# Modulated norm, convolution, chunked attention, gating and product-key expert layer

A Trainium2 kernel in raw Bass, and a series of changes to it. Each change is traced through the code, then its result is given.

Five engine programs run side by side and are ordered only by semaphores: SP and the Pool queue load data, the PE multiplies, ScalarE applies functions and empties PSUM, and the DVE does the elementwise work. General product tiles rotate through PSUM banks 0 to 3 under `tile_done` and `bank_free`. The attention loop has `TB * PAIRS` = 16 steps: scores in banks 0 to 3, gate tiles in banks 4 and 5, transposed probabilities in bank 6, outputs in bank 7. Meanwhile the DVE's sums `macc`, stored inside `gates`, are turned into modulation columns by the PE's `modulation(q)`, partly in spare columns of bank 3. Later steps merge the gated projections, normalise again and run the product-key expert layer.

## The inputs

The reference program's inputs, by name, type and shape:

~~~text
x: float32 [1, 512, 1024]
c: float32 [1, 1024]
w_ada: float32 [1, 1024, 6144]
b_ada: float32 [1, 6144]
g_norm1: float32 [1, 1024]
w_in: float32 [1, 1024, 3840]
w_dw: float32 [1, 31, 512]
b_dw: float32 [1, 512]
ln_g: float32 [1, 512]
ln_b: float32 [1, 512]
w_conv_out: float32 [1, 512, 1024]
w_attn_out: float32 [1, 512, 1024]
attn_sinks: float32 [1, 8]
w_out: float32 [1, 1024, 1024]
g_norm2: float32 [1, 1024]
w_pq: float32 [1, 1024, 2048]
sub_keys: float32 [1, 8, 2, 128, 128]
peer_u: float32 [1, 16384, 1024]
peer_v: float32 [1, 16384, 1024]
g_final: float32 [1024]
~~~

## The kernel

This version passes the check below. Parts that the changes do not touch are left out, as marked.

~~~python
import math
import numpy as np
import concourse.bass as bass
from concourse import mybir
from contextlib import ExitStack
P = 128
D = 1024
T = 512
KT = D // P
TB = T // P
CT = 4
TAPS = 31
TAPS_BEFORE = 15
HEADS = 8
HD = 64
PAIRS = HEADS // 2
KEYS = 256
PH = 8
NK = 128
TOPK = 16
SLOTS = PH * TOPK
ROWBUF = 8
EPS = 1e-6
DB = TB - 1
DT = DB * P
XT = NK
HT = 32
PIECES = DT // HT
PRING = 3
EARLY = XT // 8
BODY = 16
LATE = BODY - BODY // 8
TURNS = XT // BODY
R_CONV, R_GATE, R_PROJ, R_WOUT, R_PQ, ROUNDS = 0, 1, 3, 4, 5, 7
MODS = 6
CAND = 65
N_RMS1 = 0
N_CONV = 1
N_QKV = N_CONV + 2 * CT
N_LN = N_QKV + 6
N_PROJ = N_LN + 2
N_WOUT = N_PROJ + 2 * KT - 4
N_RMS2 = N_WOUT + KT
N_PQ = N_RMS2 + 1
N_TOK = N_PQ + 2 * PH
N_G2 = N_TOK + 2 * TB + 2
N_LIST = N_G2 + 2
BANKS = 4
def build(nc, stream, wada, wqkv, skT, xT, cols, rows, biasd, identd, puT, pu, pv, gmat, hsave, out):
    f32, f32r, i32, u32 = mybir.dt.float32, mybir.dt.float32r, mybir.dt.int32, mybir.dt.uint32
    ALU, ACT, AX = mybir.AluOpType, mybir.ActivationFunctionType, mybir.AxisListType
    NEG = -3.0e38
    with ExitStack() as ctx:
        def sb(name, shape, dt=f32):
            return ctx.enter_context(nc.sbuf_tensor(name, shape, dt))
        def sem(name):
            return ctx.enter_context(nc.semaphore(name))
        big = sb("big", [P, 4 * D * 4])
        wring = big[:, 0:8 * D].rearrange("p (s j k c) -> p s j k c", s=4, j=2, k=KT)
        hT = big[:, 8 * D:12 * D].rearrange("p (k t) -> p k t", k=KT)
        nT = big[:, 12 * D:16 * D].rearrange("p (k t) -> p k t", k=KT)
        mid = sb("mid", [P, 6 * D])
        qkvw = mid[:, :].rearrange("p (j k c) -> p j k c", j=6, k=KT)
# ... lines 64 to 77 left out
        nsink = sb("nsink", [P, HEADS])
        attnT = sb("attnT", [P, PAIRS, T])
        att = sb("att", [P, 8 * T])
        vtok = att[:, 5 * T:6 * T].rearrange("p (b d) -> p b d", b=TB)
# ... lines 82 to 99 left out
        ssum = sb("ssum", [P, TB])
        sstd = sb("sstd", [P, TB])
        srstd = sb("srstd", [P, TB])
        front = ExitStack()
        gates = front.enter_context(nc.sbuf_tensor("gates", [P, 2 * KT, T], f32))
        PADT = T + TAPS - 1
        WORK = CT * PADT + CT * T + 2 * T + PAIRS * T + T
        W = front.enter_context(nc.sbuf_tensor("work", [P, WORK], f32))
        u = W[:, 0:CT * PADT].rearrange("p (m t) -> p m t", m=CT)
        o0 = CT * PADT
        y = W[:, o0:o0 + CT * T].rearrange("p (m t) -> p m t", m=CT)
        o0 += CT * T
        sg = W[:, o0:o0 + 2 * T].rearrange("p (m t) -> p m t", m=2)
        o0 += 2 * T
        qT = W[:, o0:o0 + PAIRS * T].rearrange("p (m t) -> p m t", m=PAIRS)
        o0 += PAIRS * T
        kT = W[:, o0:o0 + T]
        front.close()
        macc = gates[:, 2 * KT - 2 * MODS:2 * KT, :].rearrange("p (q a) t -> p q (a t)", q=MODS)
        xs = sb("xs", [P, 2, KT, DT], f32r)
        As = sb("As", [P, 2, 2, DT], f32r)
        Us = sb("Us", [P, 2, 2, D], f32r)
        Vs = sb("Vs", [P, 2, 2, D], f32r)
        b_ada, g1, g2 = colv[:, 0:48], colv[:, 48:56], colv[:, 56:64]
        b_dw, ln_g, ln_b = colv[:, 64:68], colv[:, 68:72], colv[:, 72:76]
        w_dw = colv[:, 76:76 + CT * TAPS].rearrange("p (m k) -> p m k", m=CT)
        ccol = colv[:, 200:208]
        gfin = rowv[:, HEADS:HEADS + D]
        Q = mid[:, :]
        qh = Q[:, 0:4 * T].rearrange("p (e s t) -> p e s t", e=2, s=2)
        sc = Q[:, 4 * T:4 * T + 2 * 8 * NK].rearrange("p (e r n) -> p e r n", e=2, r=8)
        o1 = 4 * T + 2 * 8 * NK
        sc2 = Q[:, o1:o1 + 8 * NK].rearrange("p (r n) -> p r n", r=8)
        o1 += 8 * NK
        cand, cand2 = (Q[:, o1 + e * 512:o1 + e * 512 + TB * CAND].rearrange("p (b n) -> p b n", b=TB) for e in range(2))
        hot = low[:, 2 * D:4 * D].rearrange("p (s b k a) -> p s b k a", s=2, b=TB, k=TOPK)
        A4 = attnT[:, :, :].rearrange("p m (b h k) -> p m b h k", h=PH, k=TOPK)
        bests, gw, isel, jsel = (A4[:, q] for q in range(4))
        eight = lambda o: att[:, o:o + TB * 2 * TOPK]
        vals, vidx = (eight(o).rearrange("p (b s k) -> p b s k", b=TB, s=2) for o in (0, 128))
        vidf = [eight(o).rearrange("p (b s k) -> p b s k", b=TB, s=2) for o in (256, 384)]
# ... lines 141 to 161 left out
        ps = ctx.enter_context(nc.psum_tensor("ps", [P, 8, 512], f32))
        PT_B, O_B = ps[:, 6, :], ps[:, 7, :]
        MOD = ps[:, 7, 0:MODS * KT]
        MOD2 = ps[:, 3, KEYS:KEYS + MODS * KT]
        small_here = sem("small_here")
        x_here = sem("x_here")
# ... lines 168 to 176 left out
        tile_done = sem("tile_done")
        bank_free = [sem(f"bank_free{b}") for b in range(BANKS)]
        mod_done = sem("mod_done")
        mod_ready = sem("mod_ready")
        sq_ready, sq_used = sem("sq_ready"), sem("sq_used")
# ... lines 182 to 214 left out
        def freed(eng, n):
            eng.wait_ge(bank_free[n % BANKS], n // BANKS + 1)
        block = ctx.enter_context(nc.Block())
        @block.sync
        def _(sp):
            sp.dma_start(colv[:, :], cols).then_inc(small_here, 16)
            def load_round(r, wait):
                for s in range(4):
                    if wait:
                        sp.wait_ge(pair_begun, r * 4 + s - 2)
                    sp.dma_start(wring[:, s, :, :, :].rearrange("p a b c -> p (a b c)"),
                                 stream[bass.ds(r * 4 + s, 1), :, :].rearrange("a p f -> (a p) f")
                                 ).then_inc(w_here[s], 16)
            def load_ada(g, wait):
                for e in range(4):
                    if wait:
                        sp.wait_ge(ada_used, g * 4 + e - 3)
                    sp.dma_start(aring[:, e, :], wada[bass.ds(g * 4 + e, 1), :, :].rearrange("a p f -> (a p) f")
                                 ).then_inc(ada_here[e], 16)
# ... lines 234 to 242 left out
            sp.dma_start(rowv[:, :], rows).then_inc(late_here, 16)
            sp.wait_ge(ada_used, MODS * KT)
            sp.dma_start(bias, biasd).then_inc(late_here, 16)
            sp.dma_start(skw, skT).then_inc(late_here, 16)
# ... lines 247 to 251 left out
            def load_u(n, e):
                sp.dma_start(uraw[:, e, :], puT[bass.ds(n, 1), :, :].rearrange("a p f -> (a p) f")
                             ).then_inc(u_here[e], 16)
            for n in range(2):
                load_u(n, n)
            def piece_to_dram(r, k):
                sp.wait_ge(g_taken, r * 24 + 8 * (k + 1) + 4)
                sp.dma_start(gmat[bass.ds(r * PRING + k, 1), :, :].rearrange("a p f -> (a p) f"),
                             piece[:, k, :, :].rearrange("p i t -> p (i t)")).then_inc(piece_out[k], 16)
# ... lines 261 to 266 left out
            def load_v(g, e):
                sp.wait_ge(vlo_ready, g * BODY + 2 * e + 2)
                sp.dma_start(vraw[:, e % 2, :, :],
                             pv[bass.ds((g * BODY + 2 * e) * P, 2 * P), :].rearrange("(a p) f -> p a f", p=P)
                             ).then_inc(v_here[e % 2], 16)
            def load_g(g, q):
                sp.wait_ge(a_ready, g * BODY + 4 * q + 4)
                sp.dma_start(graw[:, q % 2, :, :, :].rearrange("p h a t -> p h (a t)"),
                             gmat[:, :, bass.ds((g * BODY + 4 * q) * HT, 4 * HT)].rearrange("h p f -> p h f")
                             ).then_inc(g_here[q % 2], 16)
            def load_turn(g, last=False):
                i = 0
                for e in range(BODY // 2):
                    if e % 2 == 0:
                        load_g(g, e // 2)
                    load_v(g, e)
                    for _ in range(1 if e % 4 == 3 else 2):
                        if not (last and i >= LATE - 2):
                            sp.wait_ge(ulo_ready, g * LATE + i + 1)
                            load_u(g * LATE + (EARLY + 2 + i), i % 2)
                        i += 1
# ... lines 288 to 301 left out
        def _(pool):
# ... lines 303 to 313 left out
            STEPS = 9
# ... lines 315 to 318 left out
                    def pstep(ins):
                        n[0] += 1
                        ins.then_inc(pool_step, 1)
                        pool.wait_ge(pool_step, h2 * (2 * STEPS) + n[0])
                        nc.gpsimd.sem_inc(pool_turn, 1)
# ... lines 324 to 337 left out
            def rest_early(n, e):
                pool.wait_ge(uhi_ready, n + 1)
                nc.gpsimd.sem_inc(pool_turn, 1)
                nc.gpsimd.tensor_tensor(Us[:, e, 1, :], uraw[:, e, :], Us[:, e, 0, :].bitcast(f32), ALU.subtract
                                        ).then_inc(ulo_early, 1)
# ... lines 343 to 346 left out
            def fetch(table, k0, r0, wait):
                for s in range(ROWBUF):
                    if wait:
                        pool.wait_ge(row_used, k0 + (r0 - ROWBUF + s + 1))
                    nc.gpsimd.tensor_copy(islot[:, s:s + 1], eidx[:, bass.ds(k0 + s, 1)]).then_inc(slot_copied, 1)
                    pool.wait_ge(slot_copied, k0 + (r0 + s + 1))
                    nc.gpsimd.sem_inc(pool_turn, 1)
                    nc.gpsimd.indirect_dma_start(
                        out=row[:, s, :], out_offset=None, in_=table,
                        in_offset=bass.IndirectOffsetOnAxis(ap=islot[:, s:s + 1], axis=0)).then_inc(row_here[s], 16)
            pool.wait_ge(idx_ready, 1)
# ... lines 358 to 365 left out
        def _(pe):
            def bank(n):
                if n >= BANKS:
                    pe.wait_ge(bank_free[n % BANKS], n // BANKS)
                return ps[:, n % BANKS, :]
            def column_sums(n, sq0, count):
                o = bank(n)
                for k in range(count):
                    pe.wait_ge(sq_ready, sq0 + k + 1)
                    mm = nc.tensor.matmul(o, ones[:, :], sq[:, (sq0 + k) % 2, :], start=(k == 0), stop=(k == count - 1))
                    mm.then_inc(sq_used if k < count - 1 else tile_done, 1)
            def modulation(q):
                pe.wait_ge(macc_ready, q + 1)
                for c in range(KT):
                    mm = nc.tensor.matmul((MOD if q < 2 else MOD2)[:, q * KT + c:q * KT + c + 1], macc[:, q, c * P:(c + 1) * P], ones[:, 0:1],
                                          start=True, stop=True)
                return mm
            def product(o, lhs, rhs, count=KT, begins=False, need=None):
                for k in range(count):
                    if need is not None:
                        pe.wait_ge(n_ready, need + k + 1)
                    mm = nc.tensor.matmul(o, lhs(k), rhs(k), start=(k == 0), stop=(k == count - 1))
                    if begins and k == 0:
                        mm.then_inc(pair_begun, 1)
                return mm
            pe.wait_ge(consts, 1)
            column_sums(N_RMS1, 0, KT)
            modulation(0)
            modulation(1).then_inc(mod_done, 1)
            for s in range(4):
                pe.wait_ge(w_here[s], (R_CONV + 1) * 16)
                for j in range(2):
                    mm = product(bank(N_CONV + 2 * s + j), lambda k: wring[:, s, j, k, :], lambda k: nT[:, k, :], begins=j == 0,
                                 need=0 if s == 0 and j == 0 else None)
                    mm.then_inc(tile_done, 1)
            pe.wait_ge(qkvw_here, 16)
            for j in range(5):
                mm = product(bank(N_QKV + j), lambda k: qkvw[:, j, k, :], lambda k: nT[:, k, :])
                mm.then_inc(tile_done, 1)
            o = bank(N_QKV + 5)
            for b in range(TB):
                mm = product(o[:, b * P:(b + 1) * P], lambda k: nT[:, k, b * P:(b + 1) * P], lambda k: qkvw[:, 5, k, :])
            mm.then_inc(tile_done, 1)
            pe.wait_ge(mod_ready, 1)
            for j in range(2, 6):
                freed(pe, N_QKV + j)
            pe.wait_ge(late_here, 64)
            def att_scores(a):
                b, m = divmod(a, PAIRS)
                if a >= 2:
                    pe.wait_ge(s_biased, a - 1)
                if a % 2 and a // 2 + 1 in range(2, MODS):
                    q = a // 2 + 1
                    mm = modulation(q)
                    if q == MODS - 1:
                        mm.then_inc(mod_done, 1)
                k0, c0 = (0, P) if b == 0 else ((b - 1) * P, 0)
                for e in range(2):
                    mm = nc.tensor.matmul(ps[:, 2 * (a % 2) + e, c0:KEYS], qT[e * HD:(e + 1) * HD, m, b * P:(b + 1) * P],
                                          kT[e * HD:(e + 1) * HD, k0:(b + 1) * P], start=True, stop=True)
                mm.then_inc(s_done, 1)
            def gate_tile(a):
                s, j = a % 8 // 2, a % 2
                if j == 0:
                    pe.wait_ge(w_here[s], (a // 8 + R_GATE + 1) * 16)
                if a >= 2:
                    pe.wait_ge(gate_taken, a - 1)
                mm = product(ps[:, 4 + a % 2, :], lambda k: wring[:, s, j, k, :], lambda k: nT[:, k, :], begins=j == 0)
                mm.then_inc(gate_done, 1)
            def att_out(a):
                b, m = divmod(a, PAIRS)
                tiles = (1,) if b == 0 else (0, 1)
                pe.wait_ge(p_ready, a + 1)
                if a >= 1:
                    pe.wait_ge(pt_ready, a)
                for e in range(2):
                    for c in tiles:
                        mm = nc.tensor.transpose(PT_B[:, (2 * e + c) * P:(2 * e + c + 1) * P],
                                                 pexp[:, a % 2, e, c * P:(c + 1) * P], ident[:, :])
                mm.then_inc(pt_done, 1)
                if a + 2 < TB * PAIRS:
                    att_scores(a + 2)
                if a + 1 < TB * PAIRS:
                    gate_tile(a + 1)
                pe.wait_ge(pt_ready, a + 1)
                if m == 0 and b >= 1:
                    pe.wait_ge(o_ready, b)
                for e in range(2):
                    for c in tiles:
                        mm = nc.tensor.matmul(O_B[e * HD:(e + 1) * HD, m * P:(m + 1) * P],
                                              vtok[:, b - 1 + c, e * HD:(e + 1) * HD], ptsb[:, a % 2, 2 * e + c, :],
                                              start=(c == tiles[0]), stop=(c == 1))
                if m == PAIRS - 1:
                    mm.then_inc(o_done, 1)
            att_scores(0)
            att_scores(1)
            gate_tile(0)
            for a in range(TB * PAIRS):
                att_out(a)
            pe.wait_ge(s_biased, TB * PAIRS)
            pe.wait_ge(mod_ready, 2)
            o = bank(N_LN)
            pe.wait_ge(y_ready, CT)
            mm = product(o, lambda k: ones[:, :], lambda k: y[:, k, :], CT)
            mm.then_inc(tile_done, 1)
            def attn_projection(d):
                if d == 0:
                    pe.wait_ge(gate_taken, 2 * KT)
                    pe.wait_ge(o_ready, TB)
                if d % 2 == 0:
                    pe.wait_ge(w_here[d // 2], (R_PROJ + 1) * 16)
                mm = product(ps[:, 4 + d, :], lambda k: wring[:, d // 2, d % 2, CT + k, :], lambda k: attnT[:, k, :], CT)
                mm.then_inc(attn_projected, 1)
            attn_projection(0)
# ... lines 480 to 483 left out
            for s in range(4):
                if s >= 2:
                    pe.wait_ge(w_here[s], (R_PROJ + 1) * 16)
                for j in range(2):
                    d = 2 * s + j
                    n = N_PROJ + (d if d < 4 else 2 * d - 4)
                    mm = product(bank(n), lambda k: wring[:, s, j, k, :], lambda k: y[:, k, :], CT, begins=j == 0)
                    mm.then_inc(tile_done, 1)
                    if d >= 4:
                        mm = product(bank(n + 1), lambda k: wring[:, s, j, CT + k, :], lambda k: attnT[:, k, :], CT)
                        mm.then_inc(tile_done, 1)
            pe.wait_ge(merged, KT)
            for s in range(4):
                pe.wait_ge(w_here[s], (R_WOUT + 1) * 16)
                for j in range(2):
                    mm = product(bank(N_WOUT + 2 * s + j), lambda k: wring[:, s, j, k, :], lambda k: gates[:, k, :],
                                 begins=j == 0)
                    mm.then_inc(tile_done, 1)
            column_sums(N_RMS2, KT + CT, KT)
            for r in range(2):
                for s in range(4):
                    pe.wait_ge(w_here[s], (r + R_PQ + 1) * 16)
                    for j in range(2):
                        n0 = N_PQ + 2 * s + j
                        pe.wait_ge(bank_free[n0 % BANKS], r * 2 + n0 // BANKS)
                        mm = product(ps[:, n0 % BANKS, :], lambda k: wring[:, s, j, k, :], lambda k: nT[:, k, :],
                                     begins=j == 0, need=KT if r == s == j == 0 else None)
                        mm.then_inc(tile_done, 1)
                    pe.wait_ge(bank_free[(N_PQ + 2 * s) % BANKS], r * 2 + (N_PQ + 2 * s) // BANKS + 1)
                    pe.wait_ge(bank_free[(N_PQ + 2 * s + 1) % BANKS], r * 2 + (N_PQ + 2 * s + 1) // BANKS + 1)
                    pe.wait_ge(sc_ready, r * 4 + s + 1)
                    for b in range(TB):
                        for half in range(2):
                            mm = nc.tensor.matmul(
                                ps[:, 4 + b // 2, ((b % 2) * 2 + half) * NK:((b % 2) * 2 + half + 1) * NK],
                                qh[:, s % 2, half, b * P:(b + 1) * P],
                                skw[:, bass.ds(r * 8 + 2 * s + half, 1), :].rearrange("p a n -> p (a n)"),
                                start=True, stop=True)
                    mm.then_inc(sc_done, 1)
            for w in range(2 * TB + 2):
                b, half = divmod(w, 2)
                src, b = (hT, b) if b < TB else (nT, 0)
                o = bank(N_TOK + w)
                for q in range(4):
                    mm = nc.tensor.transpose(o[:, q * P:(q + 1) * P], src[:, 4 * half + q, b * P:(b + 1) * P],
# ... lines 529 to 547 left out
            def hidden(n, e, early=False):
                if early:
                    pe.wait_ge(ulo_early, n + 1)
                else:
                    pe.wait_ge(ulo_ready, n - (EARLY - 1))
                pe.wait_ge(gel_ready, n + 1)
                for k in range(KT):
                    hi, lo = (Us[:, e, w, k * P:(k + 1) * P] for w in range(2))
                    for a, b in ((hi, 0), (hi, 1), (lo, 0)):
                        mm = nc.tensor.matmul(ps[:, 6 + e, 0:DT], a, xs[:, b, k, :],
                                              start=(k == 0 and a is hi and b == 0), stop=(k == KT - 1 and a is lo))
                mm.then_inc(u_done, 1)
            pe.wait_ge(xlo_ready, KT)
# ... lines 561 to 571 left out
            def output(o, e, last=False):
                pe.wait_ge(alo_ready, o + (1 + 3))
                pe.wait_ge(vlo_ready, o + (1 + 4))
                for b in range(DB):
                    hi, lo = (As[:, e, w, b * P:(b + 1) * P] for w in range(2))
                    for a, w in ((hi, 0), (hi, 1), (lo, 0)):
                        for half in range(2):
                            mm = nc.tensor.matmul(ps[:, 2 * b + half, :], a, Vs[:, e, w, half * T:(half + 1) * T],
                                                  start=False, stop=(last and a is lo))
                mm.then_inc(v_done, 1)
            def dense_turn(g, last=False):
                for d in range(BODY):
                    nxt = d + 1
                    if nxt % 8 != 7 and not (last and nxt == BODY):
                        i = nxt - nxt // 8
                        hidden(g * LATE + (EARLY + i), i % 2)
                    output(g * BODY + d, d % 2, last and d == BODY - 1)
            hidden(EARLY, 0, True)
            pe.wait_ge(g_taken, PIECES * 8 + 4)
# ... lines 591 to 597 left out
        def _(act):
            f = nc.scalar.activation
            act.wait_ge(small_here, 16)
            f(cond[:, :], ccol, ACT.Silu).then_inc(cond_ready, 1)
            def squares(src, n0, used, count, need):
                for k in range(count):
                    need(k)
                    if k >= 2:
                        act.wait_ge(sq_used, used + k - 1)
                    f(sq[:, (n0 + k) % 2, :], src(k), ACT.Square).then_inc(sq_ready, 1)
            def root(n, count):
                act.wait_ge(tile_done, n + 1)
                f(std, ps[:, n % BANKS, :], ACT.Sqrt, bias=eps[:, 0:1], scale=1.0 / count
                  ).then_inc(bank_free[n % BANKS], 1)
            def modulate(stage, shift0):
                for k in range(KT):
                    act.wait_ge(scaled, stage * KT + k + 1)
                    f(nT[:, k, :], nT[:, k, :], ACT.Identity, scale=coef[:, stage, k:k + 1],
                      bias=mod[:, shift0 + k:shift0 + k + 1]).then_inc(n_ready, 1)
            act.wait_ge(x_here, 16)
            squares(lambda k: hT[:, k, :], 0, 0, KT, lambda k: None)
            act.wait_ge(consts, 3)
            root(N_RMS1, D)
            act.wait_ge(mod_ready, 1)
            modulate(0, 0)
            for m in range(CT):
                n = N_CONV + 2 * m + 1
                act.wait_ge(tile_done, n + 1)
                if m >= 2:
                    freed(act, n - 5)
                f(sg[:, m % 2, :], ps[:, n % BANKS, :], ACT.Sigmoid).then_inc(bank_free[n % BANKS], 1)
            for j in range(6):
                n = N_QKV + j
                act.wait_ge(tile_done, n + 1)
                dst = (qT[:, j, :] if j < 4 else kT[:, :] if j == 4 else
                       vtok[:, :, :].rearrange("p b d -> p (b d)"))
                f(dst, ps[:, n % BANKS, :], ACT.Copy, scale=HD ** -0.5 if j < 4 else 1.0
                  ).then_inc(bank_free[n % BANKS], 1)
            def att_evac(a):
                b = a // PAIRS
                act.wait_ge(pt_done, a + 1)
                s0 = P if b == 0 else 0
                view = lambda t: t.rearrange("p (e k) -> p e k", e=2)[:, :, s0:KEYS]
                f(view(ptsb[:, a % 2, :, :].rearrange("p c q -> p (c q)")), view(PT_B), ACT.Copy).then_inc(pt_ready, 1)
                if a % PAIRS == PAIRS - 1:
                    act.wait_ge(o_done, b + 1)
                    f(attnT[:, :, b * P:(b + 1) * P], O_B.rearrange("p (m q) -> p m q", m=PAIRS), ACT.Copy
                      ).then_inc(o_ready, 1)
            def gate_evac(a):
                act.wait_ge(gate_done, a + 1)
                f(gates[:, a, :], ps[:, 4 + a % 2, :], ACT.Copy).then_inc(gate_taken, 1)
            for a in range(TB * PAIRS):
                c0 = P if a < PAIRS else 0
                act.wait_ge(nmx_ready, a + 1)
                if a >= 2:
                    act.wait_ge(pt_done, a - 1)
                for e in range(2):
                    f(pexp[:, a % 2, e, c0:KEYS], ssb[:, a % 2, e, c0:KEYS], ACT.Exp, bias=nmx[:, a % 2, e:e + 1],
                      accum_out=rs[:, a % 2, e:e + 1])
                f(es[:, a % 2, :], mx[:, a % 2, :], ACT.Exp).then_inc(exp_done, 1)
                if a >= 1:
                    att_evac(a - 1)
                    gate_evac(a - 1)
            att_evac(TB * PAIRS - 1)
            gate_evac(TB * PAIRS - 1)
            squares(lambda k: y[:, k, :], KT, KT - 1, CT, lambda k: act.wait_ge(yc_ready, k + 1))
            root(N_LN + 1, CT * P)
            for m in range(CT):
                act.wait_ge(yn_ready, m + 1)
                f(y[:, m, :], y[:, m, :], ACT.Silu, scale=ln_g[:, m:m + 1], bias=ln_b[:, m:m + 1]).then_inc(silu_ready, 1)
            act.wait_ge(gate_taken, TB * PAIRS)
            for j in (0, 2, 1, 3):
                f(gates[:, 4 * j:4 * j + 4, :], gates[:, 4 * j:4 * j + 4, :], ACT.Sigmoid).then_inc(gates_ready, 1)
            squares(lambda k: hT[:, k, :], KT + CT, KT + CT - 2, KT, lambda k: freed(act, N_WOUT + k))
            root(N_RMS2, D)
            act.wait_ge(mod_ready, 3)
            modulate(1, 3 * KT)
            for k in range(KT):
                act.wait_ge(n_ready, KT + k + 1)
                f(xs[:, 0, k, :], nT[:, k, P:T], ACT.Copy).then_inc(xhi_ready, 1)
            nc.scalar.sem_inc(sc_ready, 1)
            nc.scalar.sem_inc(sc_free, 2)
            with act.Fori(0, PH // 2) as h2:
                h = h2 * 2
                for e in range(2):
                    for half in range(2):
                        n0 = N_PQ + 2 * e + half
                        act.wait_ge(tile_done, h * 2 + n0 + 1)
                        f(qh[:, e, half, :], ps[:, n0 % BANKS, :], ACT.Copy).then_inc(bank_free[n0 % BANKS], 1)
                    act.wait_ge(sc_done, h + e + 1)
                    act.wait_ge(sc_free, h + e + 1)
# ... lines 689 to 693 left out
            for w in range(2 * TB + 2):
                n = N_TOK + w
                act.wait_ge(tile_done, n + 1)
                dst, q = (h_out, w) if w < 2 * TB else (n_tok, w - 2 * TB)
                f(dst[:, q * T:(q + 1) * T], ps[:, n % BANKS, :], ACT.Copy).then_inc(bank_free[n % BANKS], 1)
            for half in range(2):
                n = N_G2 + half
                act.wait_ge(tile_done, n + 1)
                f(g2row[:, half * T:(half + 1) * T], ps[:, n % BANKS, :], ACT.Copy).then_inc(bank_free[n % BANKS], 1)
            for q in range(3):
                n = N_LIST + q
                act.wait_ge(tile_done, n + 1)
                f(lists[:, q, :], ps[:, n % BANKS, 0:DT], ACT.Copy).then_inc(bank_free[n % BANKS], 1)
            def round_u(n, e, g):
                act.wait_ge(u_here[e], g * 16 + 16)
                act.wait_ge(u_done, n + 1)
                f(Us[:, e, 0, :], uraw[:, e, :], ACT.Copy).then_inc(uhi_ready, 1)
# ... lines 711 to 768 left out
        def _(dve):
            v = nc.vector
            count = [0]
            def step(ins):
                count[0] += 1
                ins.then_inc(dve_step, 1)
            def settled():
                dve.wait_ge(dve_step, count[0])
            def scale_rows(stage, between=None):
                n = N_RMS2 if stage else N_RMS1
                freed(dve, n)
                step(v.reciprocal(rstd, std))
                settled()
                for k in range(KT):
                    if stage and k == 0:
                        dve.wait_ge(gate_done, 2 * KT)
                    v.tensor_tensor(nT[:, k, :], hT[:, k, :], rstd, ALU.mult).then_inc(scaled, 1)
                    if between and k == 3:
                        between()
            def take_mod(done, c0, c1):
                dve.wait_ge(mod_done, done)
                return v.tensor_tensor(mod[:, c0:c1], (MOD if done == 1 else MOD2)[:, c0:c1], b_ada[:, c0:c1], ALU.add)
            dve.wait_ge(cond_ready, 1)
            def modulation(q):
                for k in range(KT):
                    dve.wait_ge(ada_here[k % 4], 16 * (2 * q + k // 4 + 1))
                    if k == 0:
                        i = v.tensor_scalar(macc[:, q, :], aring[:, k % 4, :], cond[:, k:k + 1], None, ALU.mult)
                    else:
                        dve.wait_ge(ada_used, q * KT + k)
                        i = v.scalar_tensor_tensor(macc[:, q, :], aring[:, k % 4, :], cond[:, k:k + 1],
                                                   macc[:, q, :], ALU.mult, ALU.add)
                    if k < KT - 1:
                        i.then_inc(ada_used, 1)
                    else:
                        i.then_inc(macc_ready, 1)
                        dve.wait_ge(macc_ready, q + 1)
                        v.sem_inc(ada_used, 1)
            def first_coefficients():
                step(take_mod(1, 0, 2 * KT))
                settled()
                v.scalar_tensor_tensor(coef[:, 0, :], mod[:, KT:2 * KT], 1.0, g1, ALU.add, ALU.mult
                                       ).then_inc(mod_ready, 1)
# ... lines 812 to 816 left out
            for m in range(CT):
                modulation(m + 2)
                n = N_CONV + 2 * m
                dve.wait_ge(tile_done, n + 1)
                freed(dve, n + 1)
                v.tensor_tensor(u[:, m, TAPS - 1:PADT], ps[:, n % BANKS, :], sg[:, m % 2, :], ALU.mult
                                ).then_inc(bank_free[n % BANKS], 1)
            dve.wait_ge(late_here, 64)
            step(v.tensor_scalar(nsink[:, :], rowv[:, 0:HEADS], -1.0, None, ALU.mult))
            settled()
            def att_norm(a):
                c0 = P if a < PAIRS else 0
                dve.wait_ge(exp_done, a + 1)
                step(v.tensor_tensor(den[:, a % 2, :], rs[:, a % 2, :], es[:, a % 2, :], ALU.add))
                settled()
                step(v.reciprocal(rden[:, a % 2, :], den[:, a % 2, :]))
                settled()
                for e in range(2):
                    i = v.tensor_scalar(pexp[:, a % 2, e, c0:KEYS], pexp[:, a % 2, e, c0:KEYS],
                                        rden[:, a % 2, e:e + 1], None, ALU.mult)
                i.then_inc(p_ready, 1)
            tap_end = [0] * CT
            def conv_tap(k):
                for m in range(CT):
                    if k == 0:
                        i = v.tensor_scalar(y[:, m, :], u[:, m, 0:T], w_dw[:, m, 0:1], b_dw[:, m:m + 1],
                                            ALU.mult, ALU.add)
                    else:
                        dve.wait_ge(dve_step, tap_end[m])
                        i = v.scalar_tensor_tensor(y[:, m, :], u[:, m, k:k + T], w_dw[:, m, k:k + 1], y[:, m, :],
                                                   ALU.mult, ALU.add)
                    if k < TAPS - 1:
                        step(i)
                        tap_end[m] = count[0]
                    else:
                        i.then_inc(y_ready, 1)
            for k in range(TAPS_BEFORE):
                conv_tap(k)
            for a in range(TB * PAIRS):
                m = a % PAIRS
                c0 = P if a < PAIRS else 0
                S = ps[:, 2 * (a % 2):2 * (a % 2) + 2, :]
                dve.wait_ge(s_done, a + 1)
                if a >= 2:
                    dve.wait_ge(exp_done, a - 1)
                v.tensor_tensor(ssb[:, a % 2, :, c0:KEYS], S[:, :, c0:KEYS], bias[:, 2 * m:2 * m + 2, c0:KEYS],
                                ALU.add).then_inc(s_biased, 1)
                dve.wait_ge(s_biased, a + 1)
                step(v.tensor_reduce(mx[:, a % 2, :], ssb[:, a % 2, :, c0:KEYS], axis=AX.X, op=ALU.max))
                settled()
                step(v.scalar_tensor_tensor(nmx[:, a % 2, :], mx[:, a % 2, :], -1.0, nsink[:, 2 * m:2 * m + 2],
                                            ALU.mult, ALU.min))
                settled()
                v.tensor_tensor(mx[:, a % 2, :], nmx[:, a % 2, :], nsink[:, 2 * m:2 * m + 2], ALU.subtract
                                ).then_inc(nmx_ready, 1)
                if a >= 1:
                    att_norm(a - 1)
                if a < TAPS - TAPS_BEFORE:
                    conv_tap(TAPS_BEFORE + a)
                if a == TB * PAIRS - 1:
                    take_mod(2, 2 * KT, 6 * KT).then_inc(mod_ready, 1)
                    dve.wait_ge(mod_ready, 2)
                    v.scalar_tensor_tensor(coef[:, 1, :], mod[:, 4 * KT:5 * KT], 1.0, g2, ALU.add, ALU.mult
                                           ).then_inc(mod_ready, 1)
            att_norm(TB * PAIRS - 1)
            dve.wait_ge(y_ready, CT)
            dve.wait_ge(tile_done, N_LN + 1)
            v.tensor_scalar(rstd, ps[:, N_LN % BANKS, :], 1.0 / (CT * P), None, ALU.mult
                            ).then_inc(bank_free[N_LN % BANKS], 1)
            freed(dve, N_LN)
            for m in range(CT):
                v.tensor_tensor(y[:, m, :], y[:, m, :], rstd, ALU.subtract).then_inc(yc_ready, 1)
            freed(dve, N_LN + 1)
            step(v.reciprocal(rstd, std))
            settled()
            dve.wait_ge(yc_ready, CT)
            for m in range(CT):
                v.tensor_tensor(y[:, m, :], y[:, m, :], rstd, ALU.mult).then_inc(yn_ready, 1)
            for d in range(KT):
                n = N_PROJ + (d if d < 4 else 2 * d - 4)
                if d % 4 == 0:
                    dve.wait_ge(gates_ready, 2 * (d // 4) + 2)
                if d < 4:
                    dve.wait_ge(attn_projected, d + 1)
                dve.wait_ge(tile_done, n + (1 if d < 4 else 2))
                v.tensor_tensor(gates[:, d, :], ps[:, n % BANKS, :], gates[:, d, :], ALU.mult
                                ).then_inc(bank_free[n % BANKS], 1)
                if d < 4:
                    v.tensor_tensor(gates[:, KT + d, :], ps[:, 4 + d, :], gates[:, KT + d, :], ALU.mult
                                    ).then_inc(attn_merged, 1)
                    dve.wait_ge(attn_merged, d + 1)
                else:
                    v.tensor_tensor(gates[:, KT + d, :], ps[:, (n + 1) % BANKS, :], gates[:, KT + d, :], ALU.mult
                                    ).then_inc(bank_free[(n + 1) % BANKS], 1)
                    freed(dve, n + 1)
                freed(dve, n)
                v.tensor_tensor(gates[:, d, :], gates[:, d, :], gates[:, KT + d, :], ALU.add).then_inc(merged, 1)
            dve.wait_ge(mod_ready, 2)
            for d in range(KT):
                n = N_WOUT + d
                dve.wait_ge(tile_done, n + 1)
                v.scalar_tensor_tensor(hT[:, d, :], ps[:, n % BANKS, :], mod[:, 2 * KT + d:2 * KT + d + 1], hT[:, d, :],
                                       ALU.mult, ALU.add).then_inc(bank_free[n % BANKS], 1)
            for k in range(4, KT):
                freed(dve, N_WOUT + k)
# ... lines 922 to 925 left out
            def hstep(ins, h):
                per[0] += 1
                ins.then_inc(dve_step, 1)
            def hsettled(h, e, k):
                dve.wait_ge(dve_step, h * k + base + per[0])
                v.sem_inc(dve_turn, 1)
            STEPS = 72
# ... lines 933 to 1034 left out
            def rest_u(n, e):
                dve.wait_ge(uhi_ready, n + 1)
                v.tensor_tensor(Us[:, e, 1, :], uraw[:, e, :], Us[:, e, 0, :].bitcast(f32), ALU.subtract
                                ).then_inc(ulo_ready, 1)
# ... lines 1039 to 1059 left out
            def dot(g, s):
                dve.wait_ge(row_here[s], (g + 1) * 16)
                v.tensor_tensor_reduce(out=row[:, s, :], in0=row[:, s, :], in1=n_tok, scale=1.0, scalar=0.0,
                                       op0=ALU.mult, op1=ALU.add, accum_out=dot1[:, s:s + 1]).then_inc(row_used, 1)
            def dots_out(g):
                dve.wait_ge(row_used, g * ROWBUF + ROWBUF)
                v.tensor_copy(dots[:, bass.ds(g * ROWBUF, ROWBUF)], dot1[:, :]).then_inc(dots_ready, 1)
                dve.wait_ge(dots_ready, g + 1)
            def add_row(g, s):
                dve.wait_ge(row_here[s], (g + 1) * 16)
                dve.wait_ge(row_used, g * ROWBUF + (s - 1))
                v.scalar_tensor_tensor(acc[:, s % 2, :], row[:, s, :],
                                       act_w[:, bass.ds(g * ROWBUF + (s - SLOTS), 1)],
                                       acc[:, s % 2, :], ALU.mult, ALU.add).then_inc(row_used, 1)
            def dense_turn(g, rows, last=False):
                for d in range(BODY):
                    nxt = d + 1
                    if nxt % 8 != 7 and not (last and nxt == BODY):
                        i = nxt - nxt // 8
                        rest_u(g * LATE + (EARLY + i), i % 2)
                    weigh(g, d)
                    for s in (2 * (d % 4), 2 * (d % 4) + 1):
                        rows(g * 4 + d // 4, s)
                    if rows is dot and d % 4 == 3:
                        dots_out(g * 4 + d // 4)
# ... lines 1085 to 1112 left out
def slope_bias():
    slopes = (2.0 ** (-8.0 * np.arange(1, HEADS + 1) / HEADS)).astype(np.float32)
    q = np.arange(P)[:, None] + P
    k = np.arange(KEYS)[None, :]
    chunk = k // HD - q // HD
    seen = (chunk == 0) | (chunk == -1)
    dist = np.abs(q - k).astype(np.float32)
    order = [m + PAIRS * e for m in range(PAIRS) for e in range(2)]
    return np.stack([np.where(seen, -slopes[h] * dist, np.float32(-1e30)) for h in order], 1).astype(np.float32)
def tiles(w):
    n = w.shape[1] // P
    return w.reshape(-1, P, n, P).transpose(2, 1, 0, 3).reshape(n, P, -1)
def kernel(x, c, w_ada, b_ada, g_norm1, w_in, w_dw, b_dw, ln_g, ln_b, w_conv_out, w_attn_out, attn_sinks, w_out,
# ... lines 1126 to 1129 left out
    A = np.asarray
# ... lines 1131 to 1155 left out
    aps = [nc.dram_tensor(k, a.shape, _mybir.dt.from_np(a.dtype), kind="ExternalInput").ap() for k, a in arrays.items()]
    out = nc.dram_tensor("out", (T, D), _mybir.dt.float32, kind="ExternalOutput").ap()
    gmat = nc.dram_tensor("gmat", (PIECES, P, NK * HT), _mybir.dt.float32, kind="Internal").ap()
    hsave = nc.dram_tensor("hsave", (P, TB * D), _mybir.dt.float32, kind="Internal").ap()
# ... lines 1160 to 1163 left out
~~~

## The check

Each version is built for the chip and then run in the instruction-level simulator with its race detector on. The run must end, and the outputs must be finite and agree with the reference within bounds. A version can fail by a data race (a PSUM bank conflict among them), a semaphore race, a deadlock, NaN or inf, wrong values, a read of memory that it has not written, or a refusal by the build. The simulator fills memory that was never written with NaN and refuses most reads of bytes that still belong to an earlier tile.

## Change 1, to the kernel above

This one passes the check and is taken as given; some later changes start from it.

~~~diff
--- before.py
+++ after.py
@@ -115,7 +115,7 @@
         o0 += PAIRS * T
         kT = W[:, o0:o0 + T]
         front.close()
-        macc = gates[:, 2 * KT - 2 * MODS:2 * KT, :].rearrange("p (q a) t -> p q (a t)", q=MODS)
+        macc = gates[:, 0:2 * MODS, :].rearrange("p (q a) t -> p q (a t)", q=MODS)
         xs = sb("xs", [P, 2, KT, DT], f32r)
         As = sb("As", [P, 2, 2, DT], f32r)
         Us = sb("Us", [P, 2, 2, D], f32r)
@@ -643,11 +643,10 @@
                     act.wait_ge(o_done, b + 1)
                     f(attnT[:, :, b * P:(b + 1) * P], O_B.rearrange("p (m q) -> p m q", m=PAIRS), ACT.Copy
                       ).then_inc(o_ready, 1)
-            def gate_evac(a):
+            for a in range(TB * PAIRS):
+                c0 = P if a < PAIRS else 0
                 act.wait_ge(gate_done, a + 1)
                 f(gates[:, a, :], ps[:, 4 + a % 2, :], ACT.Copy).then_inc(gate_taken, 1)
-            for a in range(TB * PAIRS):
-                c0 = P if a < PAIRS else 0
                 act.wait_ge(nmx_ready, a + 1)
                 if a >= 2:
                     act.wait_ge(pt_done, a - 1)
@@ -657,9 +656,7 @@
                 f(es[:, a % 2, :], mx[:, a % 2, :], ACT.Exp).then_inc(exp_done, 1)
                 if a >= 1:
                     att_evac(a - 1)
-                    gate_evac(a - 1)
             att_evac(TB * PAIRS - 1)
-            gate_evac(TB * PAIRS - 1)
             squares(lambda k: y[:, k, :], KT, KT - 1, CT, lambda k: act.wait_ge(yc_ready, k + 1))
             root(N_LN + 1, CT * P)
             for m in range(CT):
~~~

## Change 2, on top of change 1

~~~diff
--- before.py
+++ after.py
@@ -115,7 +115,7 @@
         o0 += PAIRS * T
         kT = W[:, o0:o0 + T]
         front.close()
-        macc = gates[:, 0:2 * MODS, :].rearrange("p (q a) t -> p q (a t)", q=MODS)
+        macc = gates[:, 2 * KT - 2 * MODS:2 * KT, :].rearrange("p (q a) t -> p q (a t)", q=MODS)
         xs = sb("xs", [P, 2, KT, DT], f32r)
         As = sb("As", [P, 2, 2, DT], f32r)
         Us = sb("Us", [P, 2, 2, D], f32r)
@@ -414,8 +414,8 @@
                 b, m = divmod(a, PAIRS)
                 if a >= 2:
                     pe.wait_ge(s_biased, a - 1)
-                if a % 2 and a // 2 + 1 in range(2, MODS):
-                    q = a // 2 + 1
+                if a % 2 and a > TB * PAIRS - 2 * (MODS - 2):
+                    q = MODS - 1 - (TB * PAIRS - 1 - a) // 2
                     mm = modulation(q)
                     if q == MODS - 1:
                         mm.then_inc(mod_done, 1)
~~~

The change returns `macc` to the last twelve rows of `gates` and issues `modulation(2)` to `modulation(5)` in the score steps 9, 11, 13 and 15. Two things are to be checked: whether each `modulation(q)` reads `macc` before the gate copies overwrite those rows, and whether `mod_done` and the `MOD2` columns are complete when `take_mod` reads them in the last DVE iteration.

`macc[:, q, :]` is rows `4 + 2q` and `5 + 2q`. The condition holds for `a` = 9, 11, 13, 15 and gives `q` = 2, 3, 4, 5, so `modulation(q)` is in `att_scores(2q + 5)`, called from `att_out(2q + 3)`. The same step issues `gate_tile(2q + 4)` directly afterwards. The copy into row `2q + 4` waits for `gate_done` at `2q + 5`, and matmuls complete in program order, so each read ends before its rows are overwritten. Quantities 0 and 1 are read before attention.

`modulation(5)` raises `mod_done` to 2 ahead of the scores of step 15, whose last matmul raises `s_done` to 16, and DVE iteration 15 waits for both. The four calls fill columns 16 to 47 of `MOD2`, the range that `take_mod` reads; scores use columns 0 to 255 of bank 3. Each call follows a wait for `s_biased` at `a - 1`, which covers the DVE's preceding read of that bank. After that read, the next PE write there, tile `N_LN` = 15, waits for `mod_ready` at 2, raised by `take_mod` itself.

Verdict: it passes the check.

Result: the version passed the check.

## Change 3, on top of change 1

~~~diff
--- before.py
+++ after.py
@@ -414,11 +414,6 @@
                 b, m = divmod(a, PAIRS)
                 if a >= 2:
                     pe.wait_ge(s_biased, a - 1)
-                if a % 2 and a // 2 + 1 in range(2, MODS):
-                    q = a // 2 + 1
-                    mm = modulation(q)
-                    if q == MODS - 1:
-                        mm.then_inc(mod_done, 1)
                 k0, c0 = (0, P) if b == 0 else ((b - 1) * P, 0)
                 for e in range(2):
                     mm = nc.tensor.matmul(ps[:, 2 * (a % 2) + e, c0:KEYS], qT[e * HD:(e + 1) * HD, m, b * P:(b + 1) * P],
@@ -447,6 +442,10 @@
                     att_scores(a + 2)
                 if a + 1 < TB * PAIRS:
                     gate_tile(a + 1)
+                if 8 <= a < 8 + MODS - 2:
+                    mm = modulation(a - 6)
+                    if a == 7 + MODS - 2:
+                        mm.then_inc(mod_done, 1)
                 pe.wait_ge(pt_ready, a + 1)
                 if m == 0 and b >= 1:
                     pe.wait_ge(o_ready, b)
@@ -870,7 +869,7 @@
                     att_norm(a - 1)
                 if a < TAPS - TAPS_BEFORE:
                     conv_tap(TAPS_BEFORE + a)
-                if a == TB * PAIRS - 1:
+                if a == 14:
                     take_mod(2, 2 * KT, 6 * KT).then_inc(mod_ready, 1)
                     dve.wait_ge(mod_ready, 2)
                     v.scalar_tensor_tensor(coef[:, 1, :], mod[:, 4 * KT:5 * KT], 1.0, g2, ALU.add, ALU.mult
~~~

The change moves `modulation(2)` to `modulation(5)` from `att_scores` into `att_out` steps 8 to 11 and runs the second `take_mod` at iteration 14. Two things are to be checked: whether PE and DVE accesses to the bank of `MOD2` stay ordered against the score tiles there, and whether `macc[:, q, :]` is still intact in `gates` when `modulation(q)` reads it.

`MOD2` lies in bank 3, and odd score tiles use banks 2 and 3. In `att_out(9)` the PE issues `att_scores(11)`, which raises `s_done` to 12, then `gate_tile(10)`, then `modulation(3)`, which writes bank 3. DVE iteration 11 waits for `s_done` at 12 and `exp_done` at 10 and then reads `S` in its `bias` add. Neither count covers `modulation(3)`, so a PE write and a DVE read meet unordered in bank 3. The Trainium skill's PSUM page counts that as a collision even for disjoint columns. `modulation(2)` in step 8 escapes, because `p_ready` at 9 follows iteration 9's add.

`macc[:, q, :]` is rows `2q` and `2q + 1`. `att_out(8)` needs `exp_done` at 9 through `p_ready`, and by then ScalarE has copied rows 0 to 8. `modulation(2)` therefore reads gate values in rows 4 and 5, a second fault; being ordered, it shows only in the outputs, compared after the run. A third is `take_mod` in iteration 14, unordered against `att_scores(15)`. Both would be found only after iteration 11, where the race stops the run.

Verdict: it fails with a data race.

Result: the version failed with a data race.

~~~text
PsumBankConflict: PSUM bank conflict (core 0): DVE READ(ps) and the earlier PE WRITE(ps) both use PSUM bank 3, partitions 0-31, and nothing orders them: the earlier instruction is PE instruction #341 and engine DVE is only synchronized with PE instructions through #332. Two engines may not access one 2048-byte PSUM bank within the same 32-partition quadrant at the same time, reads included and whether or not their bytes overlap (here partitions 0-127 on PE and 0-127 on DVE): the bank is one single-ported RAM per partition and the hardware does not arbitrate. On trn2 the NEFF runs to completion and NRT reports TRAINIUM_NC_ERROR_TYPE_PSUM_COLLISION (NRT_EXEC_COMPLETED_WITH_ERR, code 1004), a colliding read can return corrupted data and a colliding Activation or DVE write is mostly dropped; measured for every pairing of a PE write, an Activation read or write and a DVE read or write in one block, clean across quadrants and across banks. Order the two with a semaphore wait, or put them on different banks. (neuron-cc's scheduler fences such pairs, in a pass concourse does not run; Tile serializes the accesses to each PSUM bank.)
[cut]
~~~

## Change 4, to the kernel above

~~~diff
--- before.py
+++ after.py
@@ -115,7 +115,7 @@
         o0 += PAIRS * T
         kT = W[:, o0:o0 + T]
         front.close()
-        macc = gates[:, 2 * KT - 2 * MODS:2 * KT, :].rearrange("p (q a) t -> p q (a t)", q=MODS)
+        macc = gates[:, 0:2 * MODS, :].rearrange("p (q a) t -> p q (a t)", q=MODS)
         xs = sb("xs", [P, 2, KT, DT], f32r)
         As = sb("As", [P, 2, 2, DT], f32r)
         Us = sb("Us", [P, 2, 2, D], f32r)
~~~

The change moves `macc` from the last twelve rows of `gates` to the first twelve and leaves every instruction and wait in place. Two things are to be checked: whether rows 0 to 3 of `gates` hold nothing else in use while `macc` is live, and whether `modulation(q)` has read rows `2q` and `2q + 1` before `gate_evac` writes them.

Rows 0 to 3 now hold `macc[:, 0, :]` and `macc[:, 1, :]`. The first printed write of gate values there is `gate_evac(0)`, and the `Sigmoid` loop and the merges come later still. Storage freed by `front.close()` is taken first by `xs`, whose 2 x 8 x 384 = 6144 columns equal twelve rows. Its copy from `nT` waits for `n_ready` at `KT + k + 1`, which follows `mod_ready` at 3. The DVE raises that after `take_mod` has waited for `mod_done` at 2, signalled by `modulation(5)`. So `xs` is written after the last read of `macc`.

`gate_evac(2q)` waits for `gate_done` at `2q + 1`, raised by `gate_tile(2q)`, which for `q` above 0 is in `att_out(2q - 1)`. `modulation(q)` for `q` from 2 to 5 is in `att_scores(2q - 1)`, called from `att_out(2q - 3)`: for `q` = 5, step 7 against step 9. `modulation(0)` and `modulation(1)` precede the convolution tiles. Matmuls complete in program order, as the Trainium skill's TensorE page states, so every read of rows `2q` and `2q + 1` has ended before either is overwritten.

Verdict: it passes the check.

Result: the version passed the check.
